# A change to a kernel

A Trainium2 kernel in raw Bass. Each change is traced through the code before it is run; then its result is given, and at the end why.

## The inputs

From the reference program:

~~~python
D_MODEL = 1024
BATCH = 1
SEQ = 256
DEPTH = 1
EPS = 1e-5
NEG_INF = -1e30
A_HEADS = 8
A_HEAD_DIM = 64
A_WIDTH = A_HEADS * A_HEAD_DIM
A_PATTERNS = ((128, 1), (512, 4), (2048, 16))
A_QBLOCK = 64
B_HEADS = 8
B_NOPE = 64
B_ROPE = 32
B_V = 64
B_WIDTH = B_HEADS * B_V
Q_LORA = 256
KV_LORA = 128
ROPE_THETA = 10000.0
B_QBLOCK = 128
OFF_QA = 0
OFF_KA = OFF_QA + A_WIDTH
OFF_VA = OFF_KA + A_WIDTH
OFF_CQ = OFF_VA + A_WIDTH
OFF_CKV = OFF_CQ + Q_LORA
OFF_KR = OFF_CKV + KV_LORA
OFF_GA = OFF_KR + B_ROPE
OFF_GB = OFF_GA + D_MODEL
IN_COLS = OFF_GB + D_MODEL
N_EXPERTS = 32
TOP_K = 4
D_EXPERT = D_MODEL
SWIGLU_LIMIT = 7.0
SWIGLU_ALPHA = 1.702
MOE_BLOCK = 256
kernel_name = "hybrid_dilated_mla_moe_encoder"
_drawn_inputs = setup_inputs
def setup_inputs(seed: int = 0) -> dict:
    key = jax.random.key(seed)
    ks = jax.random.split(key, 20)
    n = jax.random.normal
    f = jnp.float32
    return {
        "x": n(ks[0], (BATCH, SEQ, D_MODEL), f),
        "norm1_g": 1.0 + 0.02 * n(ks[1], (DEPTH, D_MODEL), f),
        "w_in": n(ks[2], (DEPTH, D_MODEL, IN_COLS), f) * D_MODEL ** -0.5,
        "q_a_norm_g": 1.0 + 0.02 * n(ks[3], (DEPTH, Q_LORA), f),
        "kv_a_norm_g": 1.0 + 0.02 * n(ks[4], (DEPTH, KV_LORA), f),
        "w_uq": n(ks[5], (DEPTH, Q_LORA, B_HEADS, B_NOPE + B_ROPE), f) * Q_LORA ** -0.5,
        "w_uk": n(ks[6], (DEPTH, KV_LORA, B_HEADS, B_NOPE), f) * KV_LORA ** -0.5,
        "w_uv": n(ks[7], (DEPTH, KV_LORA, B_HEADS, B_V), f) * KV_LORA ** -0.5,
        "w_a_out": n(ks[8], (DEPTH, A_WIDTH, D_MODEL), f) * A_WIDTH ** -0.5,
        "w_b_out": n(ks[9], (DEPTH, B_WIDTH, D_MODEL), f) * B_WIDTH ** -0.5,
        "w_o": n(ks[10], (DEPTH, D_MODEL, D_MODEL), f) * D_MODEL ** -0.5,
        "norm2_g": 1.0 + 0.02 * n(ks[11], (DEPTH, D_MODEL), f),
        "w_router": n(ks[12], (DEPTH, D_MODEL, N_EXPERTS), f) * D_MODEL ** -0.5,
        "b_router": 0.01 * n(ks[13], (DEPTH, N_EXPERTS), f),
        "w_gate_up": n(ks[14], (DEPTH, N_EXPERTS, D_MODEL, 2 * D_EXPERT), f) * D_MODEL ** -0.5,
        "b_gate_up": 0.02 * n(ks[15], (DEPTH, N_EXPERTS, 2 * D_EXPERT), f),
        "w_down": n(ks[16], (DEPTH, N_EXPERTS, D_EXPERT, D_MODEL), f) * D_EXPERT ** -0.5,
        "b_down": 0.02 * n(ks[17], (DEPTH, N_EXPERTS, D_MODEL), f),
        "final_g": 1.0 + 0.02 * n(ks[18], (D_MODEL,), f),
    }
def setup_inputs(seed=0):
    import zlib
    import numpy as np
    out = dict(_drawn_inputs(seed))
    spreads = {}
    factors = {'q_a_norm_g': 8.0,
     'kv_a_norm_g': 5.21,
     'b_gate_up': 5.153,
     'b_down': 24.136,
     'final_g': 24.584,
     'norm2_g': 3.252,
     'b_router': 4.075}
    for name, (base, spread) in spreads.items():
        noise = np.random.default_rng([zlib.crc32(name.encode()), seed]).standard_normal(out[name].shape)
        drawn = base * np.exp(spread * noise) if base else spread * noise
        out[name] = __import__('jax').numpy.asarray(drawn.astype(out[name].dtype))
    for name, factor in factors.items():
        out[name] = (out[name] * factor).astype(out[name].dtype)
    return out
~~~

## The kernel

This version passes the check below. Parts that the changes do not touch are left out, as marked.

~~~python
import math
from contextlib import ExitStack
import numpy as np
import concourse.bass as bass
from concourse import mybir
F32 = mybir.dt.float32
I32 = mybir.dt.int32
ALU = mybir.AluOpType
ACT = mybir.ActivationFunctionType
AX_X = mybir.AxisListType.X
P = 128
D = 1024
SEQ = 256
TT = SEQ // P
KT = D // P
EPS = 1e-5
HEADS = 8
HD = 64
AW = HEADS * HD
NOPE, ROPE = 64, 32
# ... lines 21 to 29 left out
BIG = 3e38
E = 32
TOP = 4
F = D
LIMIT, ALPHA = 7.0, 1.702
CAP = 64
ROUNDS = SEQ // CAP
BANK = 512
# ... lines 38 to 49 left out
def constants():
    p = np.arange(P)
    ident = np.eye(P)
# ... lines 53 to 60 left out
    before = (p[:, None] < p[None, :]).astype(np.float32)
    ones = np.ones((P, P))
    fold = np.tile(np.eye(E), (P // E, 1))
# ... lines 64 to 74 left out
def build(nc, x, norm1_g, w_in, q_a_norm_g, kv_a_norm_g, w_uq, w_uk, w_uv, w_a_out, w_b_out, w_o,
          norm2_g, w_router, b_router, w_gate_up, b_gate_up, w_down, b_down, final_g, table, out):
# ... lines 77 to 79 left out
    with ExitStack() as ctx:
        def sb(name, shape, dt=F32):
            return ctx.enter_context(nc.sbuf_tensor(name, shape, dt))
        def sem(name):
            return ctx.enter_context(nc.semaphore(name))
        ring = sb("ring", [P, RING, SLOT])
        xrow = sb("xrow", [P, TT, D])
        const = sb("const", [P, fixed_width])
# ... lines 88 to 93 stand in the diff
        sums = sb("sums", [P, 16])
        warm = sb("warm", [P, 2])
        soft = sb("soft", [P, 2, 8])
        logits = sb("logits", [P, TT, E + TOP])
        struck = sb("struck", [P, TT, E + TOP])
        best = sb("best", [P, TT, 8])
        strike = sb("strike", [P, TT, 8])
        chosen = sb("chosen", [P, TT, E])
        expo = sb("expo", [P, TT, E])
        routing = sb("routing", [P, TT, 2 * E])
        places = sb("places", [P, TT, ROUNDS * E])
        over = sb("over", [1, ROUNDS * E + 1], I32)
        areas = {"h": 2048, "a": 4096, "g": 4096 + TT * ROPE, "s": 3072, "o": 2048, "t": 2 * (SEQ + P)}
        arena = {n: sb(f"area_{n}", [P, w]) for n, w in areas.items()}
        def view(area, at, *shape):
            n = int(np.prod(shape))
            v = arena[area][:, at:at + n]
            if len(shape) == 2:
                v = v.rearrange("p (a b) -> p a b", a=shape[0])
            if len(shape) == 3:
                v = v.rearrange("p (a b c) -> p a b c", a=shape[0], b=shape[1])
            return v
        hT = view("h", 0, KT, SEQ)
        xs = view("a", 0, TT, D)
        qmT = view("a", 0, HEADS, SEQ)
        kT = view("a", 2048, HEADS // 2, SEQ)
        va = view("a", 3072, TT, AW)
        qTb = view("a", 0, HEADS, SEQ)
        kTb = view("a", 2048, HEADS, SEQ)
        qb = xrow[:, :, 0:HEADS * QK_B]
        kcat = view("g", 0, TT, HEADS, QK_B)
        cn = view("g", 1536, TT, Q_RANK + KV_RANK)
        cT = view("g", 2304, 3, SEQ)
        rope_a = view("g", 3072, TT, HEADS, ROPE)
        rope_b = view("g", 3584, TT, HEADS, ROPE)
        kr = view("g", 4096, TT, ROPE)
        gateT = view("g", 0, 2 * KT, SEQ)
        vb = view("s", 0, TT, AW)
        probs = view("s", 1024, 2, TT, SEQ)
        probsT = view("s", 2048, 2, TT, SEQ)
        oT = view("o", 0, HEADS, SEQ)
# ... lines 135 to 143 stand in the diff
        actT = view("g", 3584, BANK)
        gf = view("s", 0, D)
# ... lines 146 to 153 stand in the diff
        log_count = arena["t"][:, SEQ + P:2 * (SEQ + P)]
        def cst(name):
            a, n = place[name]
            return const[:, a:a + n]
        ident = cst("ident")
        cos2 = cst("cos").rearrange("p (t n) -> p t n", t=TT)
        sin2 = cst("sin").rearrange("p (t n) -> p t n", t=TT)
# ... lines 161 to 166 stand in the diff
        loaded = [sem(f"slot_loaded{s}") for s in range(RING)]
        freed = sem("ring_freed")
        squares, power, ms = sem("squares"), sem("power"), sem("mean_squares")
        xs_ready, hT_ps, hT_v, hT_a = sem("xs_ready"), sem("hT_ps"), sem("hT_vector"), sem("hT_scalar")
        zeroed, cleared = sem("zeroed"), sem("cleared")
        lat_sq, cn_ready, kr_ready = sem("latent_squares"), sem("cn_ready"), sem("kr_ready")
        q_ready, k_ready = sem("q_ready"), sem("k_ready")
        cT_ps, cT_ready = sem("cT_ps"), sem("cT_ready")
        va_ready = sem("va_ready")
        uq_half, qb_ready, kvb_ready = sem("uq_half"), sem("qb_ready"), sem("kvb_ready")
        roped, rope_step = sem("roped"), sem("rope_step")
        s_done, max_ready, dve_step = sem("scores_done"), sem("max_ready"), sem("dve_step")
        exp_done, probs_ready = sem("exp_done"), sem("probs_ready")
        pT_ps, pT_ready, pv_done, o_ready = sem("probsT_ps"), sem("probsT_ready"), sem("pv_done"), sem("o_ready")
        bT_ps, bq_ready, bk_ready = sem("bT_ps"), sem("bq_ready"), sem("bk_ready")
        gz_ready, gates_on = sem("gate_z_ready"), sem("gates_on")
# ... lines 183 to 195 stand in the diff
        v_up, v_cl, v_sig, v_act, v_aTd, v_aT, v_yd, v_y = (sem("over_" + n) for n in (
            "up_done", "clamped", "sig", "act", "actT_done", "actT", "y_done", "y"))
        v_cl2, v_raised = sem("over_clamped_up"), sem("over_raised")
        total, fin_sq, fin_ready, s_out = sem("total"), sem("fin_squares"), sem("fin_ready"), sem("stored")
        x_rows = x[0].rearrange("(t p) d -> p t d", p=P)
        out_rows = out[0].rearrange("(t p) d -> p t d", p=P)
# ... lines 202 to 215 left out
        def _(sp):
# ... lines 217 to 235 left out
            for t in range(TT):
                sp.dma_start(xrow[:, t:t + 1, :], x_rows[:, t:t + 1, :]).then_inc(s_x[t], 16)
# ... lines 238 to 256 left out
            with sp.If(any_over > 0):
                done = sp.alloc_register("over_done_sp")
                sp.reg_mov(done, 0)
                with sp.Fori(1, ROUNDS) as r:
                    with sp.Fori(0, E) as e:
                        need = sp.value_load(over[0:1, bass.ds(r * E + e, 1)])
                        with sp.If(need > 0):
# ... lines 264 to 266 left out
                            sp.wait_ge(scattered, k + 1)
                            for j in range(UP_SLOTS):
                                sp.dma_start(ring[:, j:j + 1, :], up_rows[:, bass.ds(row + j, 1), :]).then_inc(v_loaded, 16)
                            for j in range(DOWN_SLOTS):
                                sp.dma_start(slot(UP_SLOTS + j, 2, D), down_rows[:, bass.ds(row + 2 * j, 2), :]).then_inc(v_loaded, 16)
# ... lines 272 to 275 left out
        def _(pool):
# ... lines 277 to 279 left out
            pool.tensor_tensor(sums[:, 2:4], sums[:, 2:4], eps[:, 0:2], ALU.pow).then_inc(power, 1)
            pool.wait_ge(hT_ps, 4)
            pool.memset(qmT, 0.0).then_inc(cleared, 1)
            pool.wait_ge(ms, 2)
            pool.tensor_tensor(sums[:, 8:12], sums[:, 8:12], eps[:, 0:4], ALU.pow).then_inc(power, 1)
            steps = 0
            def turn(rows, a, b, heads):
                nonlocal steps
                half = ROPE // 2
                if heads:
                    c, s = (t.unsqueeze(2).to_broadcast([P, TT, HEADS, ROPE]) for t in (cos2, sin2))
                else:
                    c, s = cos2, sin2
                pool.tensor_tensor(a, rows, c, ALU.mult).then_inc(rope_step, 1)
                pool.tensor_tensor(b, rows, s, ALU.mult).then_inc(rope_step, 1)
                steps += 2
                pool.wait_ge(rope_step, steps)
                if heads:
                    pool.tensor_tensor(rows[:, :, :, 0:half], a[:, :, :, 0:half], b[:, :, :, half:ROPE], ALU.add)
                    return pool.tensor_tensor(rows[:, :, :, half:ROPE], a[:, :, :, half:ROPE], b[:, :, :, 0:half], ALU.add)
                pool.tensor_tensor(rows[:, :, 0:half], a[:, :, 0:half], b[:, :, half:ROPE], ALU.add)
                return pool.tensor_tensor(rows[:, :, half:ROPE], a[:, :, half:ROPE], b[:, :, 0:half], ALU.add)
            pool.wait_ge(kr_ready, 1)
            turn(kr, kr_c[:, :, :], kr_b[:, :, :], False).then_inc(rope_step, 1)
            steps += 1
            pool.wait_ge(rope_step, steps)
            pool.tensor_copy(kcat[:, :, :, NOPE:QK_B], kr.unsqueeze(2).to_broadcast([P, TT, HEADS, ROPE])).then_inc(roped, 1)
# ... lines 307 to 326 stand in the diff
            with nc.allow_non_contiguous_dma(reason="norm weights as columns, 1.4k words"):
# ... lines 328 to 333 stand in the diff
            for t in range(TT):
                act.wait_ge(s_x[t], 16)
                act.activation(arena["h"][:, t * D:(t + 1) * D], xrow[:, t, :], ACT.Square, accum_out=sums[:, t:t + 1]).then_inc(squares, 1)
            act.wait_ge(s_small, 48)
            act.wait_ge(squares, TT)
            for j in (2, 3):
                act.wait_ge(hT_ps, j + 1)
                for k in range(2):
                    last = act.activation(hT[:, 2 * j + k, :], ps[:, j, k * SEQ:(k + 1) * SEQ], ACT.Copy,
                                          scale=g1[:, 2 * j + k:2 * j + k + 1])
                last.then_inc(hT_a, 1)
            for t in range(TT):
                act.wait_ge(freed, through("latent"))
                act.activation(cn[:, t, 0:Q_RANK], ps[:, 4 + t, 0:Q_RANK], ACT.Square, accum_out=sums[:, 4 + t:5 + t])
                act.activation(cn[:, t, Q_RANK:], ps[:, 4 + t, Q_RANK:Q_RANK + KV_RANK], ACT.Square,
                               accum_out=sums[:, 6 + t:7 + t]).then_inc(lat_sq, 1)
# ... lines 350 to 354 left out
            def exps(k):
                act.wait_ge(max_ready, k + 1)
                for t in range(TT):
                    src, scale = (probs[:, k % 2, t, :], 1.0) if k < HEADS else (ps[:, k % 2, t * SEQ:(t + 1) * SEQ], SCALE_B)
                    last = act.activation(probs[:, k % 2, t, :], src, ACT.Exp, bias=soft[:, k % 2, t:t + 1], scale=scale,
                                          accum_out=soft[:, k % 2, 2 + t:3 + t])
                last.then_inc(exp_done, 1)
            def take_probsT(k):
                act.wait_ge(pT_ps, k + 1)
                act.activation(probsT[:, k % 2], ps[:, 2 + k % 2, :].rearrange("p (a b) -> p a b", a=TT), ACT.Copy).then_inc(pT_ready, 1)
# ... lines 365 to 370 left out
            for k in range(HEADS):
# ... lines 372 to 374 left out
                if k in (2, 3):
# ... lines 376 to 378 left out
                    act.activation(qb[:, t, 5 * QK_B:], ps[:, 7, 0:3 * QK_B], ACT.Copy).then_inc(qb_ready, 1)
                if k in (4, 5):
                    act.wait_ge(freed, through(("uk", "uv")[k - 4]))
                    for t in range(TT):
                        if k == 4:
                            last = act.activation(kcat[:, t, :, 0:NOPE], ps[:, 6 + t, :].rearrange("p (h e) -> p h e", h=HEADS), ACT.Copy)
                        else:
                            last = act.activation(vb[:, t, :], ps[:, 6 + t, :], ACT.Copy)
                    last.then_inc(kvb_ready, 1)
            for p in range(HEADS // 2):
                act.wait_ge(bT_ps, 2 * p + 1)
                act.activation(qTb[0:QK_B, 2 * p:2 * p + 2, :], ps[0:QK_B, 4 + (2 * p) % 4, :].rearrange("p (a b) -> p a b", a=2),
                               ACT.Copy).then_inc(bq_ready, 1)
            act.wait_ge(bT_ps, HEADS)
            act.dma_start(xrow[:, :, :], x_rows).then_inc(s_xagain, 16)
            exps(HEADS)
            exps(HEADS + 1)
            for k in range(HEADS, 2 * HEADS):
                take_probsT(k)
                if k + 2 < 2 * HEADS:
# ... lines 399 to 423 stand in the diff
            def take_mix(dst):
                return act.activation(dst, ps[:, MIX, :], ACT.Copy)
            act.wait_ge(gathered, 1)
# ... lines 427 to 432 stand in the diff
                    act.wait_ge(gathered, e + 2)
                    take_mix(x_e).then_inc(xe_ready, 1)
                    act.wait_ge(xT_done, e + 2)
                    take_mix(xT_e[:, (u + 1) % 2]).then_inc(xT_ready, 1)
                    act.wait_ge(gT_done, e + 1)
                    take_mix(gatedT[:, u % 2].rearrange("p a b -> p (a b)")).then_inc(gT_ready, 1)
# ... lines 439 to 441 left out
                    act.activation(y_e, ps[:, Y, :], ACT.Copy).then_inc(y_ready, 1)
            act.wait_ge(over_ready, 1)
            any_over = act.value_load(over[0:1, ROUNDS * E:ROUNDS * E + 1])
            with act.If(any_over > 0):
                done = act.alloc_register("over_done_act")
                act.reg_mov(done, 0)
                with act.Fori(1, ROUNDS) as r:
                    with act.Fori(0, E) as e:
                        need = act.value_load(over[0:1, bass.ds(r * E + e, 1)])
                        with act.If(need > 0):
# ... lines 452 to 457 left out
                            take_mix(gatedT[:, 0].rearrange("p a b -> p (a b)")).then_inc(v_gT, 1)
                            act.wait_ge(v_cl, k + 1)
                            act.activation(sig, gate_c, ACT.Sigmoid, scale=ALPHA).then_inc(v_sig, 1)
                            act.wait_ge(v_yd, k + 1)
                            act.activation(y_e, ps[:, Y, :], ACT.Copy).then_inc(v_y, 1)
                            act.reg_add(done, done, 1)
# ... lines 464 to 475 stand in the diff
            def step_wait():
                dve.wait_ge(dve_step, step[0])
            def stepped(ins):
                ins.then_inc(dve_step, 1)
                step[0] += 1
            dve.wait_ge(squares, TT)
            dve.tensor_scalar(sums[:, 2:4], sums[:, 0:2], 1.0 / D, EPS, ALU.mult, ALU.add).then_inc(ms, 1)
            dve.wait_ge(power, 1)
            for t in range(TT):
                dve.wait_ge(s_x[t], 16)
                dve.tensor_scalar(xs[:, t, :], xrow[:, t, :], sums[:, 2 + t:3 + t], None, ALU.mult).then_inc(xs_ready, 1)
            dve.wait_ge(s_small, 48)
            for j in (0, 1):
                dve.wait_ge(hT_ps, j + 1)
                dve.tensor_tensor(hT[:, 2 * j:2 * j + 2, :], ps[:, j, :].rearrange("p (a b) -> p a b", a=2),
                                  g1[:, 2 * j:2 * j + 2].unsqueeze(2).to_broadcast([P, 2, SEQ]), ALU.mult).then_inc(hT_v, 1)
            dve.wait_ge(lat_sq, TT)
            stepped(dve.tensor_scalar(sums[:, 8:10], sums[:, 4:6], 1.0 / Q_RANK, EPS, ALU.mult, ALU.add))
            dve.tensor_scalar(sums[:, 10:12], sums[:, 6:8], 1.0 / KV_RANK, EPS, ALU.mult, ALU.add).then_inc(ms, 1)
# ... lines 495 to 503 left out
            dve.wait_ge(cleared, 1)
# ... lines 505 to 512 left out
            dve.tensor_scalar(cT[:, 2, :], ps[:, 7, 0:SEQ], gkv[:, 0:1], None, ALU.mult).then_inc(cT_ready, 1)
            def maxes(k):
# ... lines 515 to 529 left out
                step_wait()
                dve.tensor_scalar(soft[:, b, 0:2], soft[:, b, 6:8], -1.0 if k < HEADS else -SCALE_B, None, ALU.mult).then_inc(max_ready, 1)
            def norms(k):
# ... lines 533 to 535 left out
                step_wait()
# ... lines 537 to 539 left out
            def take_o(p):
                dve.wait_ge(pv_done, p + 1)
# ... lines 542 to 559 left out
                dve.tensor_copy(kTb[0:QK_B, 2 * p:2 * p + 2, :], ps[0:QK_B, 4 + (2 * p + 1) % 4, :].rearrange("p (a b) -> p a b", a=2)).then_inc(bk_ready, 1)
            maxes(HEADS)
            maxes(HEADS + 1)
# ... lines 563 to 568 stand in the diff
                    norms(k + 2)
                if k > HEADS and k % 2 == 0:
                    take_o(k // 2 - 1)
# ... lines 572 to 574 left out
            for d in range(KT):
                dve.wait_ge(ab_done, d + 1)
                dve.wait_ge(gates_on, d % 4 + 1)
                stepped(dve.tensor_tensor(gateT[:, d:d + KT + 1:KT, :], gateT[:, d:d + KT + 1:KT, :],
                                          ps[:, d % 4, :].rearrange("p (a b) -> p a b", a=2), ALU.mult))
# ... lines 580 to 623 stand in the diff
                stepped(dve.tensor_scalar(places[:, :, r * E:(r + 1) * E], struck[:, :, 0:E], -float(1 + CAP * r), None, ALU.add))
            step_wait()
            def build_picks(b, je):
                for t in range(TT):
                    last = dve.tensor_scalar(pick[:, b, t, :], slots[:, 0:CAP], places[:, t, bass.ds(je, 1)], None, ALU.is_equal)
                return last
            def build_gated(b, e, je):
                for t in range(TT):
                    dve.tensor_scalar(gated[:, b, t, :], slots, places[:, t, bass.ds(je, 1)], routing[:, t, bass.ds(e, 1)],
                                      ALU.is_equal, ALU.mult)
                return dve.tensor_copy(expert_row[:, b, :], ident[:, bass.ds(e, 1)].to_broadcast([P, CAP]))
# ... lines 635 to 641 left out
            stepped(dve.tensor_tensor(expo[:, :, :], expo[:, :, :], chosen[:, :, :], ALU.mult))
            step_wait()
            stepped(dve.tensor_reduce(sums[:, 4:6], expo[:, :, :], AX_X, ALU.add))
            step_wait()
            stepped(dve.reciprocal(sums[:, 6:8], sums[:, 4:6]))
            step_wait()
            for t in range(TT):
# ... lines 649 to 663 stand in the diff
                    dve.wait_ge(up_done, e + 1)
                    clamp_gate().then_inc(clamped, 1)
# ... lines 666 to 668 left out
                    dve.scalar_tensor_tensor(out=up_c, in0=up_c, scalar=1.0, in1=gate_c, op0=ALU.add, op1=ALU.mult).then_inc(raised, 1)
                    dve.wait_ge(raised, e + 1)
                    dve.wait_ge(sig_ready, e + 1)
                    dve.tensor_tensor(act_v, up_c, sig, ALU.mult).then_inc(act_ready, 1)
                    dve.wait_ge(actT_done, e + 1)
# ... lines 674 to 683 stand in the diff
                    with dve.Fori(0, E) as e:
                        need = dve.value_load(over[0:1, bass.ds(r * E + e, 1)])
                        with dve.If(need > 0):
                            k = dve.snap(done)
                            build_picks(0, r * E + e)
                            build_gated(0, e, r * E + e).then_inc(v_pick, 1)
# ... lines 690 to 694 left out
                            dve.scalar_tensor_tensor(out=up_c, in0=up_c, scalar=1.0, in1=gate_c, op0=ALU.add, op1=ALU.mult).then_inc(v_raised, 1)
                            dve.wait_ge(v_raised, k + 1)
                            dve.wait_ge(v_sig, k + 1)
                            dve.tensor_tensor(act_v, up_c, sig, ALU.mult).then_inc(v_act, 1)
                            dve.wait_ge(v_aTd, k + 1)
                            dve.tensor_copy(actT, ps[:, MIX, :]).then_inc(v_aT, 1)
                            dve.wait_ge(scattered, k + 2)
                            dve.reg_add(done, done, 1)
# ... lines 703 to 716 stand in the diff
                pe.wait_ge(loaded[n % RING], 16 * (n // RING + 1))
            pe.wait_ge(s_const, 16)
            pe.wait_ge(xs_ready, TT)
            for j in range(4):
                for k in range(2):
                    for t in range(TT):
                        a = (2 * j + k) * P
                        last = pe.transpose(ps[:, j, k * SEQ + t * P:k * SEQ + (t + 1) * P], xs[:, t, a:a + P], ident)
# ... lines 725 to 727 left out
            for k in range(KT):
# ... lines 729 to 731 left out
                for t in range(TT):
                    last = pe.matmul(ps[:, 4 + t, 0:LATENT], hT[:, k, t * P:(t + 1) * P], w[:, k % 4, :], start=k == 0, stop=k == KT - 1)
# ... lines 734 to 767 left out
            def attend(p):
# ... lines 769 to 777 left out
                last.then_inc(pv_done, 1)
# ... lines 779 to 849 left out
            for d in range(KT):
# ... lines 851 to 857 left out
                for m in range(2):
                    w = slot(FIRST["out"] + d // 4 * 2 + m, 4, BANK)
# ... lines 860 to 862 left out
                    if m == 0 and d % 4 == 3:
                        last.then_inc(freed, 1)
# ... lines 865 to 870 stand in the diff
                        arrived(FIRST["wo"] + k // 2)
                    if t == 0:
                        pe.wait_ge(merged, k + 1)
                    w = slot(FIRST["wo"] + k // 2, 2, D)
                    for n in range(2):
                        last = pe.matmul(ps[:, 4 + 2 * t + n, :], gateT[:, k, t * P:(t + 1) * P], w[:, k % 2, n * BANK:(n + 1) * BANK],
                                         start=k == 0, stop=k == KT - 1)
                    if t == 0 and k == 0:
                        last.then_inc(freed, 1)
                    if t == 0 and k == KT - 1:
# ... lines 881 to 910 stand in the diff
                        last = pe.matmul(ps[n * CAP:(n + 1) * CAP, MIX, :], pick[:, b, t, :], h2[:, t, n * BANK:(n + 1) * BANK],
                                         start=t == 0, stop=t == TT - 1)
                return last
            def turn(rows):
# ... lines 915 to 924 stand in the diff
                return rows[:, a:a + CAP]
            def up_tile(b, k, w):
                for bank in (GATE, UP):
                    for n in range(2):
                        a = (bank - GATE) * F + n * BANK
                        last = pe.matmul(ps[n * CAP:(n + 1) * CAP, bank, :], lhs(xT_e[:, b], k), w[:, a:a + BANK],
                                         start=k == 0, stop=False, skip_group_check=True)
                return last
            def up_biases(b):
                for bank in (GATE, UP):
                    for n in range(2):
                        a = (bank - GATE) * F + n * BANK
                        last = pe.matmul(ps[n * CAP:(n + 1) * CAP, bank, :], expert_row[:, b, :], up_bias[:, a:a + BANK],
                                         start=False, stop=True, skip_group_check=True)
                return last
            def down_tile(k, w):
                for n in range(2):
# ... lines 942 to 968 stand in the diff
                    e = i * UNROLL + u
                    b = u % 2
# ... lines 971 to 974 left out
                    for k in range(KT):
# ... lines 976 to 983 left out
                        if k == 5:
                            pe.wait_ge(xT_ready, e + 2)
                            pe.wait_ge(gated_ready, e + 1)
                            turn_gated(b).then_inc(gT_done, 1)
                    up_biases(b).then_inc(up_done, 1)
                    pe.wait_ge(y_ready, e + 1)
                    scatter(1 - b)
# ... lines 991 to 994 left out
                    for j in range(DOWN_SLOTS):
                        n = use(UP_SLOTS + j)
                        w = slot(n, 2, D)
                        down_tile(2 * j, w[:, 0, :])
# ... lines 999 to 1005 stand in the diff
                done = pe.alloc_register("over_done_pe")
                pe.reg_mov(done, 0)
                with pe.Fori(1, ROUNDS) as r:
                    with pe.Fori(0, E) as e:
                        need = pe.value_load(over[0:1, bass.ds(r * E + e, 1)])
                        with pe.If(need > 0):
# ... lines 1012 to 1017 left out
                            turn_gated(0).then_inc(v_gTd, 1)
                            pe.wait_ge(v_loaded, k * (16 * PER_EXPERT) + 16 * PER_EXPERT)
                            for j in range(KT):
# ... lines 1021 to 1030 left out
                            scatter(0).then_inc(scattered, 1)
# ... lines 1032 to 1052 left out
~~~

## The check

Each version is built for the chip and then run in the instruction-level simulator with its race detector on. The run must end, and the outputs must be finite and agree with the reference within bounds. A version can fail by a data race, a semaphore race, a deadlock, NaN or inf, wrong values, a read of memory that it has not written, or a refusal by the build. The simulator fills memory that was never written with NaN and refuses most reads of bytes that still belong to an earlier tile.

## Change 1, to the kernel above

~~~diff
--- before.py
+++ after.py
@@ -88,6 +88,7 @@
         g1 = sb("g1", [P, KT])
         gq = sb("gq", [P, Q_RANK // P])
         gkv = sb("gkv", [P, 1])
+        g2_col = sb("g2_col", [P, KT])
         router_w = sb("router_w", [P, KT, E])
         router_b = sb("router_b", [P, E])
         eps = sb("eps", [P, 8])
@@ -135,9 +136,8 @@
         kr_b, kr_c = sb("kr_b", [P, TT, ROPE]), sb("kr_c", [P, TT, ROPE])
         h2 = view("h", 0, TT, D)
         up_bias = view("a", 0, 2 * F)
-        down_bias = view("a", 2048, D)
-        g2 = view("a", 3072, D)
-        h2T = view("g", 0, KT, SEQ)
+        g2 = view("a", 2048, D)
+        x2T = view("g", 2048, KT, SEQ)
         gate_c, up_c, sig, act_v = (view("g", 512 * n, BANK) for n in range(4))
         x_e = view("g", 2048, BANK)
         xT_e = view("g", 2560, 2, BANK)
@@ -146,8 +146,7 @@
         y_e = view("s", 1024, BANK)
         pick = view("s", 1536, 2, TT, CAP)
         expert_row = view("s", 1792, 2, CAP)
-        routT = view("s", 1920, SEQ)
-        part_rows = view("s", 2176, SEQ)
+        part_rows = view("s", 1920, TT, P)
         gated = view("o", 0, 2, TT, 4 * CAP)
         gatedT = view("o", 1024, 2, 4, P)
         dist = arena["t"][:, 0:SEQ + P]
@@ -161,6 +160,7 @@
         slots, before, ones, fold = (cst(n) for n in ("slots", "before", "ones", "fold"))
         ps = ctx.enter_context(nc.psum_tensor("ps", [P, 8, BANK], F32))
         GATE, UP, Y, MIX = 4, 5, 6, 7
+        s_g2c = sem("g2_col_loaded")
         s_x, s_const, s_tab, s_small, s_mid = (sem("x_loaded0"), sem("x_loaded1")), sem("const_loaded"), sem("table_loaded"), sem("small_loaded"), sem("mid_loaded")
         s_xagain = sem("x_again")
         s_bias = sem("bias_loaded")
@@ -183,13 +183,16 @@
         ab_done, merged = sem("ab_done"), sem("merged")
         wo_half = sem("wo_half")
         x2_ready, x2_sq, h2_ready = sem("x2_ready"), sem("x2_squares"), sem("h2_ready")
-        h2T_ps, h2T_v, h2T_a = sem("h2T_ps"), sem("h2T_vector"), sem("h2T_scalar")
+        x2T_ps, x2T_v, x2T_a = sem("x2T_ps"), sem("x2T_vector"), sem("x2T_scalar")
+        router_ready = sem("router_ready")
         part_done, part_ready, logit_done, top_ready, expo_ready = sem("part_done"), sem("part_ready"), sem("logit_done"), sem("top_ready"), sem("expo_ready")
-        chosen_ready, rout_ready, count_done, routT_ps, routT_ready = sem("chosen_ready"), sem("rout_ready"), sem("count_done"), sem("routT_ps"), sem("routT_ready")
+        chosen_ready, rout_ready, count_done = sem("chosen_ready"), sem("rout_ready"), sem("count_done")
+        first_gates, first_ps, down_bias_in = sem("first_gates"), sem("first_ps"), sem("down_bias_loaded")
         over_ready, moe_zero = sem("over_ready"), sem("moe_zero")
         pick_ready, gated_ready, gathered, xe_ready, xT_done, xT_ready = (sem(n) for n in ("pick_ready", "gated_ready", "gathered", "xe_ready", "xT_done", "xT_ready"))
         gT_done, gT_ready, up_done, clamped, sig_ready = (sem(n) for n in ("gatedT_done", "gatedT_ready", "up_done", "clamped", "sig_ready"))
         act_ready, actT_done, actT_ready, y_ready = (sem(n) for n in ("act_ready", "actT_done", "actT_ready", "y_ready"))
+        first_rows = sem("first_rows")
         clamped2, raised, scattered = sem("clamped_up"), sem("raised"), sem("scattered")
         v_loaded, v_pick, v_gathered, v_xe, v_xTd, v_xT, v_gTd, v_gT = (sem("over_" + n) for n in (
             "loaded", "pick", "gathered", "xe", "xT_done", "xT", "gatedT_done", "gatedT"))
@@ -307,20 +310,18 @@
             pool.wait_ge(qb_ready, 2)
             turn(qb.rearrange("p t (h e) -> p t h e", h=HEADS)[:, :, :, NOPE:QK_B], rope_a, rope_b, True).then_inc(roped, 1)
             pool.wait_ge(s_done, 2 * HEADS)
-            pool.memset(arena["a"][:, 0:2048 + D], 0.0).then_inc(cleared, 1)
+            pool.memset(up_bias, 0.0).then_inc(cleared, 1)
             pool.wait_ge(pv_done, HEADS)
-            pool.memset(routT, 0.0).then_inc(moe_zero, 1)
+            pool.memset(y_e, 0.0).then_inc(cleared, 1)
             pool.memset(routing[:, :, :], 0.0).then_inc(moe_zero, 1)
             pool.memset(logits[:, :, E:E + TOP], BIG).then_inc(moe_zero, 1)
             pool.memset(strike[:, :, TOP:8], BIG).then_inc(moe_zero, 1)
-            pool.wait_ge(ab_done, KT)
-            pool.memset(gatedT[:, 1], 0.0).then_inc(moe_zero, 1)
             for n in range(2 * TT):
                 t = n % TT
                 pool.wait_ge(ms, 3 + n)
                 pool.tensor_tensor(sums[:, 2 + t:3 + t], sums[:, 2 + t:3 + t], eps[:, 0:1], ALU.pow).then_inc(power, 1)
                 if n == TT - 1:
-                    pool.memset(y_e, 0.0).then_inc(y_ready, 1)
+                    pool.memset(gated[:, 1], 0.0).then_inc(moe_zero, 1)
         @block.scalar
         def _(act):
             nc.scalar.dma_start(const[:, :], table[:, 0:fixed_width]).then_inc(s_const, 16)
@@ -328,6 +329,7 @@
                 act.dma_start(g1[:, :], norm1_g[0].rearrange("(k p) -> p k", p=P)).then_inc(s_small, 16)
                 act.dma_start(gq[:, :], q_a_norm_g[0].rearrange("(k p) -> p k", p=P)).then_inc(s_small, 16)
                 act.dma_start(gkv[:, :], kv_a_norm_g[0].rearrange("(k p) -> p k", p=P)).then_inc(s_small, 16)
+                act.dma_start(g2_col[:, :], norm2_g[0].rearrange("(k p) -> p k", p=P)).then_inc(s_g2c, 16)
             act.dma_start(arena["t"][:, :], table[:, fixed_width:table_width]).then_inc(s_tab, 16)
             act.dma_start(router_w[:, :, :], w_router[0].rearrange("(k p) e -> p k e", p=P)).then_inc(s_mid, 16)
             act.dma_start(router_b[:, :], b_router[0:1, :].to_broadcast([P, E])).then_inc(s_mid, 16)
@@ -399,25 +401,26 @@
                     exps(k + 2)
             act.wait_ge(cleared, 2)
             act.dma_start(up_bias[0:E, :], b_gate_up[0]).then_inc(s_bias, 16)
-            act.dma_start(down_bias[0:E, :], b_down[0]).then_inc(s_bias, 16)
             act.dma_start(g2[:, :], norm2_g[0:1, :].to_broadcast([P, D])).then_inc(s_bias, 16)
-            act.wait_ge(pv_done, HEADS)
+            act.wait_ge(cleared, 3)
+            for n in range(2):
+                act.dma_start(y_e[n * CAP:n * CAP + E, :], b_down[0][:, n * BANK:(n + 1) * BANK]).then_inc(down_bias_in, 16)
             act.dma_start(gf[:, :], final_g.rearrange("(a d) -> a d", a=1).to_broadcast([P, D])).then_inc(s_bias, 16)
             for n in range(4):
                 act.wait_ge(gz_ready, 8)
                 act.activation(gateT[:, n:2 * KT:4, :], gateT[:, n:2 * KT:4, :], ACT.Sigmoid).then_inc(gates_on, 1)
             for t in range(TT):
+                act.wait_ge(x2T_ps, 2 * t + 2)
+                act.activation(x2T[:, 4:8, t * P:(t + 1) * P], ps[:, 2 * t + 1, :].rearrange("p (a b) -> p a b", a=4), ACT.Copy).then_inc(x2T_a, 1)
                 for n in range(2):
                     act.wait_ge(x2_ready, 2 * t + n + 1)
-                    a = 2 * D + (2 * t + n) * BANK
-                    act.activation(arena["g"][:, a:a + BANK], xrow[:, t, n * BANK:(n + 1) * BANK], ACT.Square,
+                    a = (2 * t + n) * BANK
+                    act.activation(arena["o"][:, a:a + BANK], xrow[:, t, n * BANK:(n + 1) * BANK], ACT.Square,
                                    accum_out=sums[:, 4 + 2 * t + n:5 + 2 * t + n]).then_inc(x2_sq, 1)
-                act.wait_ge(h2T_ps, 2 * t + 2)
-                act.activation(h2T[:, 4:8, t * P:(t + 1) * P], ps[:, 2 * t + 1, :].rearrange("p (a b) -> p a b", a=4), ACT.Copy).then_inc(h2T_a, 1)
             act.wait_ge(zeroed, 1)
             act.activation(warm[:, 0:1], eps[:, 0:1], ACT.Exp)
-            act.wait_ge(top_ready, 1)
-            for t in range(TT):
+            for t in range(TT):
+                act.wait_ge(top_ready, t + 1)
                 last = act.activation(expo[:, t, :], logits[:, t, 0:E], ACT.Exp, bias=sums[:, 12 + t:13 + t])
             last.then_inc(expo_ready, 1)
             act.activation(warm[:, 1:2], eps[:, 0:1], ACT.Sigmoid)
@@ -427,6 +430,8 @@
             take_mix(x_e).then_inc(xe_ready, 1)
             act.wait_ge(xT_done, 1)
             take_mix(xT_e[:, 0]).then_inc(xT_ready, 1)
+            act.wait_ge(first_ps, 1)
+            act.activation(gatedT[:, 1].rearrange("p a b -> p (a b)"), ps[:, Y, :], ACT.Copy).then_inc(y_ready, 1)
             with act.Fori(0, E // UNROLL) as i:
                 for u in range(UNROLL):
                     e = i * UNROLL + u
@@ -464,12 +469,15 @@
                         act.nop()
                 act.nop()
             for t in range(TT):
-                act.wait_ge(total, t + 1)
-                act.activation(h2[:, t, :], xrow[:, t, :], ACT.Square, accum_out=sums[:, t:t + 1]).then_inc(fin_sq, 1)
-            for t in range(TT):
-                act.wait_ge(fin_ready, t + 1)
-                act.dma_start(out_rows[:, t:t + 1, :], xrow[:, t:t + 1, :]).then_inc(s_out, 16)
-            act.wait_ge(s_out, 16 * TT)
+                for n in range(2):
+                    act.wait_ge(total, 2 * t + n + 1)
+                    act.activation(h2[:, t, n * BANK:(n + 1) * BANK], xrow[:, t, n * BANK:(n + 1) * BANK], ACT.Square,
+                                   accum_out=sums[:, 4 + 2 * t + n:5 + 2 * t + n]).then_inc(fin_sq, 1)
+            for m in range(2 * TT):
+                t, a = m // 2, m % 2 * BANK
+                act.wait_ge(fin_ready, m + 1)
+                act.dma_start(out_rows[:, t:t + 1, a:a + BANK], xrow[:, t:t + 1, a:a + BANK]).then_inc(s_out, 16)
+            act.wait_ge(s_out, 16 * 2 * TT)
         @block.vector
         def _(dve):
             step = [0]
@@ -563,6 +571,9 @@
             norms(HEADS)
             norms(HEADS + 1)
             take_gates(0)
+            dve.wait_ge(s_mid, 32)
+            dve.wait_ge(s_g2c, 16)
+            dve.tensor_tensor(router_w[:, :, :], router_w[:, :, :], g2_col[:, :].unsqueeze(2).to_broadcast([P, KT, E]), ALU.mult).then_inc(router_ready, 1)
             for k in range(HEADS, 2 * HEADS):
                 if k + 2 < 2 * HEADS:
                     maxes(k + 2)
@@ -580,44 +591,39 @@
                 step_wait()
                 dve.tensor_tensor(gateT[:, d, :], gateT[:, d, :], gateT[:, KT + d, :], ALU.add).then_inc(merged, 1)
             dve.wait_ge(s_xagain, 16)
-            dve.wait_ge(s_bias, 64)
+            dve.wait_ge(s_bias, 48)
+            dve.wait_ge(moe_zero, 3)
             for t in range(TT):
                 dve.wait_ge(*((wo_half, 1), (freed, through("wo")))[t])
                 for n in range(2):
                     dve.tensor_tensor(xrow[:, t, n * BANK:(n + 1) * BANK], xrow[:, t, n * BANK:(n + 1) * BANK], ps[:, 4 + 2 * t + n, :],
                                       ALU.add).then_inc(x2_ready, 1)
+                dve.wait_ge(x2T_ps, 2 * t + 1)
+                dve.tensor_copy(x2T[:, 0:4, t * P:(t + 1) * P], ps[:, 2 * t, :].rearrange("p (a b) -> p a b", a=4)).then_inc(x2T_v, 1)
                 dve.wait_ge(x2_sq, 2 * t + 2)
                 stepped(dve.tensor_tensor(sums[:, t:t + 1], sums[:, 4 + 2 * t:5 + 2 * t], sums[:, 5 + 2 * t:6 + 2 * t], ALU.add))
                 step_wait()
                 dve.tensor_scalar(sums[:, 2 + t:3 + t], sums[:, t:t + 1], 1.0 / D, EPS, ALU.mult, ALU.add).then_inc(ms, 1)
+                dve.wait_ge(part_done, t + 1)
+                dve.tensor_copy(part_rows[:, t, :], ps[:, 4, 0:P]).then_inc(part_ready, 1)
                 dve.wait_ge(power, 3 + t)
+                dve.wait_ge(logit_done, t + 1)
+                stepped(dve.scalar_tensor_tensor(out=logits[:, t, 0:E], in0=ps[:, 5, t * E:(t + 1) * E], scalar=sums[:, 2 + t:3 + t],
+                                                 in1=router_b[:, :], op0=ALU.mult, op1=ALU.add))
+                step_wait()
+                stepped(dve.max(best[:, t, :], logits[:, t, 0:E]))
+                step_wait()
+                dve.tensor_scalar(sums[:, 12 + t:13 + t], best[:, t, 0:1], -1.0, None, ALU.mult).then_inc(top_ready, 1)
+                stepped(dve.tensor_copy(strike[:, t, 0:TOP], best[:, t, 0:TOP]))
+                step_wait()
+                stepped(dve.match_replace(struck[:, t, :], strike[:, t, :], logits[:, t, :], -BIG))
+                step_wait()
+                dve.tensor_scalar(chosen[:, t, :], struck[:, t, 0:E], -BIG, None, ALU.is_equal).then_inc(chosen_ready, 1)
                 dve.scalar_tensor_tensor(out=h2[:, t, :], in0=xrow[:, t, :], scalar=sums[:, 2 + t:3 + t], in1=g2,
                                          op0=ALU.mult, op1=ALU.mult).then_inc(h2_ready, 1)
-                dve.wait_ge(h2T_ps, 2 * t + 1)
-                dve.tensor_copy(h2T[:, 0:4, t * P:(t + 1) * P], ps[:, 2 * t, :].rearrange("p (a b) -> p a b", a=4)).then_inc(h2T_v, 1)
-            dve.wait_ge(part_done, 1)
-            dve.tensor_copy(part_rows, ps[:, 4, 0:SEQ]).then_inc(part_ready, 1)
-            dve.wait_ge(s_mid, 32)
-            dve.wait_ge(logit_done, 1)
-            dve.wait_ge(moe_zero, 5)
-            stepped(dve.tensor_tensor(logits[:, :, 0:E], ps[:, 1, 0:TT * E].rearrange("p (t e) -> p t e", t=TT),
-                                      router_b[:, :].unsqueeze(1).to_broadcast([P, TT, E]), ALU.add))
-            step_wait()
-            for t in range(TT):
-                last = dve.max(best[:, t, :], logits[:, t, 0:E])
-            stepped(last)
-            step_wait()
-            dve.tensor_scalar(sums[:, 12:14], best[:, :, 0:1].rearrange("p t a -> p (t a)"), -1.0, None, ALU.mult).then_inc(top_ready, 1)
-            stepped(dve.tensor_copy(strike[:, :, 0:TOP], best[:, :, 0:TOP]))
-            step_wait()
-            for t in range(TT):
-                last = dve.match_replace(struck[:, t, :], strike[:, t, :], logits[:, t, :], -BIG)
-            stepped(last)
-            step_wait()
-            dve.tensor_scalar(chosen[:, :, :], struck[:, :, 0:E], -BIG, None, ALU.is_equal).then_inc(chosen_ready, 1)
-            dve.wait_ge(chosen_ready, 1)
+            dve.wait_ge(chosen_ready, TT)
             dve.wait_ge(count_done, 1)
-            stepped(dve.scalar_tensor_tensor(out=struck[:, :, 0:E], in0=ps[:, 2, 0:TT * E].rearrange("p (t e) -> p t e", t=TT),
+            stepped(dve.scalar_tensor_tensor(out=struck[:, :, 0:E], in0=ps[:, 0, 0:TT * E].rearrange("p (t e) -> p t e", t=TT),
                                              scalar=1.0, in1=chosen[:, :, :], op0=ALU.add, op1=ALU.mult))
             step_wait()
             for r in range(ROUNDS):
@@ -649,15 +655,19 @@
                 last = dve.tensor_scalar(routing[:, t, 0:E], expo[:, t, :], sums[:, 6 + t:7 + t], None, ALU.mult)
             last.then_inc(rout_ready, 1)
             dve.wait_ge(rout_ready, 1)
-            for b in range(2):
-                build_gated(b, b, b).then_inc(gated_ready, 1)
+            build_gated(0, 0, 0).then_inc(gated_ready, 1)
+            dve.wait_ge(moe_zero, 4)
+            for n in range(2):
+                a = n * 3 * CAP
+                last = dve.tensor_copy(gated[:, 1, :, a:a + E], routing[:, :, 0:E])
+            last.then_inc(first_gates, 1)
             for r in range(ROUNDS):
-                stepped(dve.tensor_scalar(over[0:1, r * E:(r + 1) * E], ps[0:1, 2, TT * E:(TT + 1) * E], float(CAP * r), None, ALU.is_gt))
-            stepped(dve.tensor_reduce(sums[0:1, 14:15], ps[0:1, 2, TT * E:(TT + 1) * E], AX_X, ALU.max))
+                stepped(dve.tensor_scalar(over[0:1, r * E:(r + 1) * E], ps[0:1, 0, TT * E:(TT + 1) * E], float(CAP * r), None, ALU.is_gt))
+            stepped(dve.tensor_reduce(sums[0:1, 14:15], ps[0:1, 0, TT * E:(TT + 1) * E], AX_X, ALU.max))
             step_wait()
             dve.tensor_scalar(over[0:1, ROUNDS * E:ROUNDS * E + 1], sums[0:1, 14:15], float(CAP), None, ALU.is_gt).then_inc(over_ready, 1)
-            dve.wait_ge(routT_ps, 1)
-            dve.tensor_copy(routT[0:E, :], ps[0:E, 3, 0:SEQ]).then_inc(routT_ready, 1)
+            dve.wait_ge(first_ps, 1)
+            build_gated(1, 1, 1).then_inc(gated_ready, 1)
             with dve.Fori(0, E // UNROLL) as i:
                 for u in range(UNROLL):
                     e = i * UNROLL + u
@@ -674,10 +684,10 @@
                     dve.tensor_copy(actT, ps[:, MIX, :]).then_inc(actT_ready, 1)
                     build_picks(u % 2, e + 2).then_inc(pick_ready, 1)
                     build_gated(u % 2, e + 2, e + 2).then_inc(gated_ready, 1)
-            dve.wait_ge(scattered, 1)
             dve.wait_ge(over_ready, 1)
             any_over = dve.value_load(over[0:1, ROUNDS * E:ROUNDS * E + 1])
             with dve.If(any_over > 0):
+                dve.wait_ge(scattered, 1)
                 done = dve.alloc_register("over_done_dve")
                 dve.reg_mov(done, 0)
                 with dve.Fori(1, ROUNDS) as r:
@@ -703,14 +713,20 @@
                         dve.nop()
                 dve.nop()
             for t in range(TT):
-                dve.tensor_tensor(xrow[:, t, :], xrow[:, t, :], ps[:, 2 * t:2 * t + 2, :].rearrange("p a b -> p (a b)"), ALU.add).then_inc(total, 1)
-            for t in range(TT):
-                dve.wait_ge(fin_sq, t + 1)
+                dve.wait_ge((first_rows, scattered)[t], 1)
+                for n in range(2):
+                    dve.tensor_tensor(xrow[:, t, n * BANK:(n + 1) * BANK], xrow[:, t, n * BANK:(n + 1) * BANK], ps[:, 2 * t + n, :],
+                                      ALU.add).then_inc(total, 1)
+            for t in range(TT):
+                dve.wait_ge(fin_sq, 2 * t + 2)
+                stepped(dve.tensor_tensor(sums[:, t:t + 1], sums[:, 4 + 2 * t:5 + 2 * t], sums[:, 5 + 2 * t:6 + 2 * t], ALU.add))
+                step_wait()
                 dve.tensor_scalar(sums[:, 2 + t:3 + t], sums[:, t:t + 1], 1.0 / D, EPS, ALU.mult, ALU.add).then_inc(ms, 1)
-            for t in range(TT):
                 dve.wait_ge(power, 5 + t)
-                dve.scalar_tensor_tensor(out=xrow[:, t, :], in0=xrow[:, t, :], scalar=sums[:, 2 + t:3 + t], in1=gf,
-                                         op0=ALU.mult, op1=ALU.mult).then_inc(fin_ready, 1)
+                for n in range(2):
+                    half = xrow[:, t, n * BANK:(n + 1) * BANK]
+                    dve.scalar_tensor_tensor(out=half, in0=half, scalar=sums[:, 2 + t:3 + t], in1=gf[:, n * BANK:(n + 1) * BANK],
+                                             op0=ALU.mult, op1=ALU.mult).then_inc(fin_ready, 1)
         @block.tensor
         def _(pe):
             def arrived(n):
@@ -865,6 +881,24 @@
                     if m == 0 and d == 4:
                         last.then_inc(freed, 1)
                 last.then_inc(ab_done, 1)
+            def turn_rows(t):
+                for j in range(2):
+                    pe.wait_ge(x2_ready, 2 * t + j + 1)
+                    for k in range(4):
+                        a = (4 * j + k) * P
+                        last = pe.transpose(ps[:, 2 * t + j, k * P:(k + 1) * P], xrow[:, t, a:a + P], ident)
+                    last.then_inc(x2T_ps, 1)
+            def route(t):
+                pe.wait_ge(router_ready, 1)
+                pe.wait_ge(x2T_v, t + 1)
+                pe.wait_ge(x2T_a, t + 1)
+                for k in range(KT):
+                    q = k % 4
+                    last = pe.matmul(ps[q * E:(q + 1) * E, 4, 0:P], router_w[:, k, :], x2T[:, k, t * P:(t + 1) * P], start=k < 4, stop=k >= 4)
+                last.then_inc(part_done, 1)
+            def add_parts(t):
+                pe.wait_ge(part_ready, t + 1)
+                pe.matmul(ps[:, 5, t * E:(t + 1) * E], part_rows[:, t, :], fold, start=True, stop=True).then_inc(logit_done, 1)
             for t in range(TT):
                 for k in range(KT):
                     if t == 0 and k % 2 == 0:
@@ -881,30 +915,22 @@
                         last.then_inc(wo_half, 1)
                     if t == 1 and k % 2:
                         last.then_inc(freed, 1)
-            for t in range(TT):
-                pe.wait_ge(h2_ready, t + 1)
-                for j in range(2):
-                    for k in range(4):
-                        a = (4 * j + k) * P
-                        last = pe.transpose(ps[:, 2 * t + j, k * P:(k + 1) * P], h2[:, t, a:a + P], ident)
-                    last.then_inc(h2T_ps, 1)
-            pe.wait_ge(s_mid, 32)
-            pe.wait_ge(h2T_v, 2)
-            pe.wait_ge(h2T_a, 2)
-            for k in range(KT):
-                q = k % 4
-                last = pe.matmul(ps[q * E:(q + 1) * E, 4, 0:SEQ], router_w[:, k, :], h2T[:, k, :], start=k < 4, stop=k >= 4)
-            last.then_inc(part_done, 1)
-            pe.wait_ge(part_ready, 1)
-            for t in range(TT):
-                last = pe.matmul(ps[:, 1, t * E:(t + 1) * E], part_rows[:, t * P:(t + 1) * P], fold, start=True, stop=True)
-            last.then_inc(logit_done, 1)
+                    if t == 1 and k == 3:
+                        turn_rows(0)
+                    if t == 1 and k == 5:
+                        route(0)
+                    if t == 1 and k == 6:
+                        add_parts(0)
+            turn_rows(1)
+            route(1)
+            add_parts(1)
             pe.wait_ge(chosen_ready, 1)
-            pe.matmul(ps[:, 2, 0:E], before, chosen[:, 0, :], start=True, stop=True)
-            pe.matmul(ps[:, 2, E:2 * E], ones, chosen[:, 0, :], start=True, stop=False)
-            pe.matmul(ps[:, 2, E:2 * E], before, chosen[:, 1, :], start=False, stop=True)
-            pe.matmul(ps[:, 2, 2 * E:3 * E], ones, chosen[:, 0, :], start=True, stop=False)
-            pe.matmul(ps[:, 2, 2 * E:3 * E], ones, chosen[:, 1, :], start=False, stop=True).then_inc(count_done, 1)
+            pe.matmul(ps[:, 0, 0:E], before, chosen[:, 0, :], start=True, stop=True)
+            pe.matmul(ps[:, 0, 2 * E:3 * E], ones, chosen[:, 0, :], start=True, stop=False, skip_group_check=True)
+            pe.matmul(ps[:, 0, E:2 * E], ones, chosen[:, 0, :], start=False, stop=False, skip_group_check=True)
+            pe.wait_ge(chosen_ready, 2)
+            pe.matmul(ps[:, 0, E:2 * E], before, chosen[:, 1, :], start=False, stop=True, skip_group_check=True)
+            pe.matmul(ps[:, 0, 2 * E:3 * E], ones, chosen[:, 1, :], start=False, stop=True, skip_group_check=True).then_inc(count_done, 1)
             def gather(b):
                 for t in range(TT):
                     for n in range(2):
@@ -915,10 +941,10 @@
                 for c in range(4):
                     last = pe.transpose(ps[:, MIX, c * P:(c + 1) * P], rows[:, c * P:(c + 1) * P], ident)
                 return last
-            def turn_gated(b):
+            def turn_gated(b, bank=MIX):
                 for n in range(2):
                     for t in range(TT):
-                        last = pe.transpose(ps[:, MIX, (2 * n + t) * P:(2 * n + t + 1) * P], gated[:, b, t, n * P:(n + 1) * P], ident)
+                        last = pe.transpose(ps[:, bank, (2 * n + t) * P:(2 * n + t + 1) * P], gated[:, b, t, n * P:(n + 1) * P], ident)
                 return last
             def lhs(rows, k):
                 a = k % 4 * P + k // 4 * CAP
@@ -942,27 +968,22 @@
                     last = pe.matmul(ps[n * CAP:(n + 1) * CAP, Y, :], lhs(actT, k), w[:, n * BANK:(n + 1) * BANK],
                                      start=k == 0, stop=k == KT - 1, skip_group_check=True)
                 return last
-            def scatter(b):
-                for t in range(TT):
+            def scatter(b, tiles=range(TT)):
+                for t in tiles:
                     for n in range(2):
                         last = pe.matmul(ps[:, 2 * t + n, :], gatedT[:, b, 2 * n + t, :], y_e, start=False, stop=False, skip_group_check=True)
                 return last
             pe.wait_ge(pick_ready, 1)
+            pe.wait_ge(h2_ready, TT)
             gather(0).then_inc(gathered, 1)
             pe.wait_ge(xe_ready, 1)
             turn(x_e).then_inc(xT_done, 1)
-            pe.wait_ge(rout_ready, 1)
-            for t in range(TT):
-                last = pe.transpose(ps[0:E, 3, t * P:(t + 1) * P], routing[:, t, 0:E], ident)
-            last.then_inc(routT_ps, 1)
-            pe.wait_ge(routT_ready, 1)
+            pe.wait_ge(first_gates, 1)
+            turn_gated(1, Y).then_inc(first_ps, 1)
             pe.wait_ge(over_ready, 1)
-            pe.wait_ge(s_bias, 64)
-            for t in range(TT):
-                for n in range(2):
-                    pe.matmul(ps[:, 2 * t + n, :], routT[:, t * P:(t + 1) * P], down_bias[:, n * BANK:(n + 1) * BANK],
-                              start=True, stop=False, skip_group_check=True)
-            pe.wait_ge(moe_zero, 5)
+            for n in range(4):
+                pe.matmul(ps[:, n, 0:2], gated[:, 1, 0, CAP:CAP + P], ident[:, 0:2], start=True, stop=False, skip_group_check=True)
+            pe.wait_ge(down_bias_in, 32)
             pe.wait_ge(xT_ready, 1)
             with pe.Fori(0, E // UNROLL) as i:
                 for u in range(UNROLL):
@@ -999,7 +1020,8 @@
                         last = down_tile(2 * j + 1, w[:, 1, :])
                         last.then_inc(freed, 1)
             pe.wait_ge(y_ready, E + 1)
-            scatter((E - 1) % 2).then_inc(scattered, 1)
+            for t in range(TT):
+                scatter((E - 1) % 2, (t,)).then_inc((first_rows, scattered)[t], 1)
             pe.wait_ge(over_ready, 1)
             any_over = pe.value_load(over[0:1, ROUNDS * E:ROUNDS * E + 1])
             with pe.If(any_over > 0):
~~~

### Trace

1. Hunks in order.
- SBUF and views: adds `g2_col`; `down_bias`, `h2T` and `routT` go; `g2` moves to a 2048..3072, `x2T` to g 2048..4096, `part_rows` to s 1920..2176.
- Semaphores: `s_g2c`, the `x2T_*` set, `router_ready`, `first_gates`, `first_ps`, `down_bias_in`, `first_rows`.
- Pool: clears `up_bias`, `y_e` and `gated[:, 1]`; the clears of `routT` and `gatedT[:, 1]` go.
- Scalar: `g2_col` load; `b_down` into `y_e`; squares into area o; `expo` per t; first `gatedT[:, 1]`; final norm and stores in halves.
- Vector: `router_w` scaled by `g2_col`; routing per t; counts in bank 0; `first_gates`; `build_gated(1, 1, 1)` after `first_ps`; final sums in halves.
- Tensor: `turn_rows`, `route` and `add_parts` inside the wo loop; counts in bank 0; bias gates turned into bank Y; a zero matmul opens banks 0..3; the last scatter is split by t.

2. Is `x2T` over live data? `gateT` is g 0..4096; rows 8..15 (g 2048..4096) are last read by the `merged` adds on Vector. The Vector copy and the Scalar copy both wait `x2T_ps`, which follows `x2_ready`, from later Vector adds. The wo matmuls still running read only g 0..2048. Closed.

3. Area a: `up_bias` 0..2048 is cleared after `s_done` 16; `g2` lies over `kTb` (2048..4096) and its DMA follows `cleared` 2, so after all score reads. `s_bias` totals 3*16=48, matching `dve.wait_ge(s_bias, 48)`. The tensor queue lost its own `s_bias` wait, but `h2_ready` reaches TT only after Vector passed 48, and `pe.wait_ge(h2_ready, TT)` carries that to `up_biases`. Closed.

4. Area s: `y_e` is 1024..1536, over `probs`; its clear follows `pv_done` 8. Then `cleared` 3 gates two DMAs into partitions 0..31 and 64..95, adding 32 to `down_bias_in`. `gf` over `vb` lost its direct `pv_done` wait, but `cleared` 3 implies it. Closed.

5. Area o: squares write o 0..2048 over `oT`, after `x2_ready`, hence after the output products. Pool clears `gated[:, 1]` (o 512..1024) at n=1 after `ms` 4; Vector gives that only after `x2_sq` 4, so all four squares are done. `moe_zero` goes 3 then 4, all from Pool in order; Vector waits 3, then 4 before filling `gated[:, 1]`. Closed.

6. Can the wo loop deadlock? For t=1, k=3 `turn_rows(0)` needs `x2_ready` 2, which needs only `wo_half`. `route(0)` at k=5 needs `x2T_v` 1, `x2T_a` 1 and `router_ready`, none of which needs later tensor work. Vector t=0 then needs `part_done` 1 and `logit_done` 1, given at k=5 and 6, before it waits for `freed` of wo. For t=1, `route(1)` and `add_parts(1)` follow the loop. `ms` runs 3, 4 and later 5, 6; `power` 3, 4, 5, 6. Closed.

7. PSUM in routing: wo fills banks 4,5 (t=0) and 6,7 (t=1). `route(0)` overwrites bank 4 after both t=0 adds, since `x2T_v` 1 comes after them. `add_parts(1)` writes bank 5 after `part_ready` 2, which follows Vector's t=0 logits read. Each quadrant q*32 has start at k=q and add at k=q+4. Closed.

8. Counts in bank 0: columns 0..32 finish, then the start at 64..96 clears the bank's bits. Columns 32..64 with start False overwrite on a clear bit; the later two matmuls add where bits are set. The Trainium skill's PSUM page states exactly this (first_mm clears bits over the bank, not data), so the values survive.

9. Bias trick: `gated[:, 1]` holds routing in columns 0..31 and 192..223. Transposes with n=0 put it at rows 0..31, n=1 at rows 64..95, matching the two blocks of `y_e`. Scalar copies Y into `gatedT[:, 1]` and gives `y_ready` 1; trip e=0 has b=0, waits 1 and runs `scatter(1)`. Trip e=1 needs 2, given by the `y_e` copy of e=0; the last wait is E+1=33. The values come out right.

10. Who may touch `gated[:, 1]` after `first_ps`? Tensor runs:
`turn_gated(1, Y).then_inc(first_ps, 1)`
`pe.wait_ge(over_ready, 1)`
`pe.matmul(ps[:, n, 0:2], gated[:, 1, 0, CAP:CAP + P], ident[:, 0:2], ...)` for n=0..3.
So four more reads of `gated[:, 1, 0, 64:192]` come after the increment. Vector runs `...then_inc(over_ready, 1)`, `dve.wait_ge(first_ps, 1)`, then `build_gated(1, 1, 1)`. Its t=0 instruction writes `gated[:, 1, 0, :]`, all 256 columns, including 64..191.

11. Does anything order that write against those reads? `first_ps` covers the transposes only, and is given before the matmuls. `over_ready` is given before the write, so it allows the reads without covering it. Tensor's next waits are `down_bias_in` and `xT_ready`, after the matmuls; `gated_ready` 2 is awaited only at e=1, k=5. Vector waits on nothing the four matmuls signal. The two are unordered in both directions, and both become ready at about the same moment, once `over_ready` and `first_ps` are up.

12. Would equal bytes excuse it? For the scatter to be right, columns 64..191 of a built `gated` must be zero too, so the numbers may well not change. It is still a write and a read of the same SBUF bytes on two engines with no semaphore between; the Trainium skill's architecture page calls unsynced concurrent access a real hazard.

13. Remaining places. The opening matmuls in banks 0..3 follow `over_ready`, after Vector's last bank 0 reads; start clears each bank's bits, so later scatters overwrite the untouched columns. Bank Y is refilled by `down_tile` only after `y_ready` 1. At the end, tile 0 totals read banks 0,1 after `first_rows` while Tensor writes 2,3: different banks. `total`, `fin_sq` and `fin_ready` each reach 4, and `s_out` reaches 64 = 16*2*2. Closed.

14. Weighing: the one fault found is that of steps 10 and 11, present on every schedule as a missing order, and before the expert loop. Deadlock, stale memory and wrong values each closed above. The race detector is expected to report Vector's `build_gated(1, 1, 1)` against Tensor's zero matmuls on `gated[:, 1, 0, 64:192]`.

Verdict before the run: it fails with a data race (chance of passing: 6 in 100).

### Result

The version failed with a data race.

~~~text
RaceCondition: Single-core race (core 0)
WRITE(area_o) without proper synchronization with prior op READ(area_o) which is PE instruction #569, but this WRITE is only synchronized with PE instructions through #565.
Prior Instruction I-2386 :  PE Matmult out=[dt.float32@ps_set+1536:[[4096, 128], [1, 2]]] in=[dt.float32@const_set:[[800, 128], [1, 2]], dt.float32@area_o_set+576:[[2048, 128], [1, 128]]] start_tensor_calc=True stop_tensor_calc=False tile_size=(128, 128) tile_position=(0, 0) 
Current Instruction I-1416 : DVE TensorScalarPtr wait:S[first_ps]>=1 out=[dt.float32@area_o_set+512:[[2048, 128], [1, 256]]] in=[dt.float32@const_set+256:[[800, 128], [1, 256]], dt.float32@places_set+1:[[256, 128], [1, 1]], dt.float32@routing_set+1:[[128, 128], [1, 1]]] op0=AluOpType.is_equal reverse0=False op1=AluOpType.mult reverse1=False apply_transpose=False is_tensor_scalar_addr=False is_scalar_tensor_tensor=False is_tensor_tensor_scan=False negate_second_output=False 
~~~

## Trying a fix

Steps 10 and 11 found this. PE #569 is the n=3 zero matmul reading area_o from 576, `gated[:, 1, 0, 64:192]`; DVE I-1416 writes from 512, ordered only through #565, the transpose giving `first_ps`. The write needs a count given after the fourth matmul.

~~~diff
--- before.py
+++ after.py
@@ -667,5 +667,5 @@
             step_wait()
             dve.tensor_scalar(over[0:1, ROUNDS * E:ROUNDS * E + 1], sums[0:1, 14:15], float(CAP), None, ALU.is_gt).then_inc(over_ready, 1)
-            dve.wait_ge(first_ps, 1)
+            dve.wait_ge(first_ps, 2)
             build_gated(1, 1, 1).then_inc(gated_ready, 1)
             with dve.Fori(0, E // UNROLL) as i:
@@ -983,5 +983,6 @@
             pe.wait_ge(over_ready, 1)
             for n in range(4):
-                pe.matmul(ps[:, n, 0:2], gated[:, 1, 0, CAP:CAP + P], ident[:, 0:2], start=True, stop=False, skip_group_check=True)
+                last = pe.matmul(ps[:, n, 0:2], gated[:, 1, 0, CAP:CAP + P], ident[:, 0:2], start=True, stop=False, skip_group_check=True)
+            last.then_inc(first_ps, 1)
             pe.wait_ge(down_bias_in, 32)
             pe.wait_ge(xT_ready, 1)
~~~

The fourth matmul raises `first_ps` to 2, and Vector waits for 2 before rebuilding `gated[:, 1]`, so every read precedes the write. Scalar still copies bank Y at 1; the second increment is ordered on Tensor after the first. Vector gives `over_ready` before its wait, so no cycle forms. The remaining risk is a fault in the expert loop or the split ending that this race hid; their counts and banks appear closed. Chance of passing: 90 in 100.

The patched version passed the check.

The run confirms that counting the fourth opening matmul in `first_ps` closes the reported race, and that nothing later in the check fails; the patched version was not run on a chip. The patch cures the fault. It gives up only the overlap of `build_gated(1, 1, 1)` with the four opening matmuls, while Scalar still copies bank Y at count 1, and no part of the change is taken back.

## Why change 1 failed

The rule that decides the case is that a semaphore increment on a Tensor matmul or transpose covers that queue's work up to the instruction and nothing issued after it; it follows from the code and the message.

Before the change the opening matmuls read `routT` and `down_bias`. No printed line rewrote either after those reads, and `gated[:, 1]` was built once before the expert loop, so no order was owed here.

On a chip the accesses are equally unordered; the skill's overview calls unsynced concurrent access a real hazard. Whether the numbers would change is not run: the columns read should be zero before and after the write.

The trace in hindsight. The forecast before the run was right. Steps 10 and 11 decided it and hold: they name the buffer, both instructions and the missing order. Step 6 says too little where `x2_ready` 2 "needs only `wo_half`": Vector also waits for `s_xagain` 16, `s_bias` 48 and `moe_zero` 3 before those adds. None of these needs later tensor work, so the step's conclusion stands.

Step 12's open doubt, whether equal bytes would excuse the overlap, is settled for the check: the detector goes by accesses. The passing run of the patched version agrees, in the simulator, with the steps that closed the remaining places.

To carry over. When a new instruction reads a buffer, check that some wait of the buffer's next writer covers that read. An increment given by an earlier instruction does not cover it, even if it covered every read before the change.
